# A change to a kernel

A Trainium2 kernel in raw Bass. Each change is traced through the code before it is run; then its result is given, and at the end why.

## The inputs

From the reference program:

~~~python
D_MODEL = 1024
BATCH = 1
SEQ = 256
DEPTH = 2
EPS = 1e-6
D_FF = 2816
CONV_WIDTH = 4
D_RG = D_MODEL // 2
RG_BLOCKS = 8
RG_C = 8.0
ML_HEADS = 4
D_ML = D_MODEL // 2
ML_HEAD_DIM = D_ML // ML_HEADS
ML_CHUNK = 128
D_AB_IN = 2 * D_RG + 4 * D_ML + 2 * ML_HEADS
NSA_HEADS = 16
NSA_GROUPS = 4
NSA_HEAD_DIM = 64
NSA_KV = NSA_GROUPS * NSA_HEAD_DIM
NSA_WIDTH = NSA_HEADS * NSA_HEAD_DIM
CMP_BLOCK = 32
CMP_STRIDE = 16
CMP_HIDDEN = 256
SEL_BLOCK = 64
SEL_TOPN = 8
WINDOW = 256
NSA_QBLOCK = 64
NSA_BRANCHES = 3
D_NSA_IN = NSA_WIDTH + 6 * NSA_KV + NSA_BRANCHES * NSA_HEADS
FORCED_SCORE = 1e6
N_EVEN = (DEPTH + 1) // 2
N_ODD = DEPTH // 2
DEPTH_2 = 1
CTX_LEN = 256
GRID_W = 64
POOL_WINDOWS = (2, 4, 8, 16)
POOL_WIDTH = D_MODEL // 2
POOL_GROUP = POOL_WIDTH // len(POOL_WINDOWS)
RET_HEADS = 4
RET_DK = 128
RET_DV = 256
RET_CHUNK = 128
ROPE_BASE = 10000.0
QK_WIDTH = RET_HEADS * RET_DK
V_WIDTH = RET_HEADS * RET_DV
OFF_POOL = 0
OFF_Q = OFF_POOL + POOL_WIDTH
def setup_inputs(seed=0):
    out = dict(first_inputs(seed))
    for name, value in second_inputs(seed + 1).items():
        if name != "x":
            out[name + "_2"] = value
    return out
def setup_inputs(seed=0):
    import zlib
    import numpy as np
    out = dict(_drawn_inputs(seed))
    spreads = {}
    factors = {'rg_b_r': 27.541,
     'rg_b_i': 8.0,
     'ml_conv_b': 5.144,
     'ml_b_i': 64.0,
     'nsa_pe_k': 8.0,
     'nsa_k_b1': 39.263,
     'nsa_v_b1': 7.943,
     'nsa_b_gate': 4.309,
     'norm_mix_g_2': 7.103,
     'norm_ffn_g_2': 36.376,
     'pool_scale_2': 3.134,
     'ret_norm_g_2': 24.036,
     'final_g_2': 7.757}
    for name, (base, spread) in spreads.items():
        noise = np.random.default_rng([zlib.crc32(name.encode()), seed]).standard_normal(out[name].shape)
        drawn = base * np.exp(spread * noise) if base else spread * noise
        out[name] = __import__('jax').numpy.asarray(drawn.astype(out[name].dtype))
    for name, factor in factors.items():
        out[name] = (out[name] * factor).astype(out[name].dtype)
    return out
~~~

## The kernel

This version passes the check below. Parts that the changes do not touch are left out, as marked.

~~~python
import concourse.bass as bass
from concourse import mybir
import numpy as np
from contextlib import ExitStack
F32 = mybir.dt.float32
F32R = mybir.dt.float32r
F16 = mybir.dt.float16
U32 = mybir.dt.uint32
ALU = mybir.AluOpType
ACT = mybir.ActivationFunctionType
AX = mybir.AxisListType
P = 128
# ... lines 13 to 29 left out
PEER_HEADS, PEER_KEYS, PEER_TOPK = 8, 128, 16
# ... lines 31 to 78 left out
class Modulation:
# ... lines 80 to 108 left out
    def make_rows(self, act, part):
        at = list(COLUMNS).index(part) + 1
# ... lines 111 to 118 left out
    def column(self, dve, n, part):
        rows = self.cond_rows(part)
        if n == COLUMNS[part][0]:
            dve.wait_ge(*self.rows_made.at(list(COLUMNS).index(part) + 1))
# ... lines 123 to 239 left out
class Kernel:
    def __init__(self, nc, dram, out):
# ... lines 242 to 258 left out
        self.R = keep("R", T)
# ... lines 260 to 268 left out
        self.first, self.tiles = 0, 0
        self.retired, self.blocks, self.update, self.closing = [], ExitStack(), None, None
# ... lines 271 to 311 left out
    def arena(self, tag, whole=False):
# ... lines 313 to 322 left out
    def highs(self, n):
        return sum(i not in WHOLE for i in range(self.first, n + 1))
    def before(self, n):
        split = [i for i in range(self.first, n) if i not in WHOLE]
# ... lines 327 to 332 left out
    def released_at(self, n, loop=0):
        return self.released.sem, loop + (n - self.first + 1)
    def need(self, pe, n, loop=0):
        i = n - self.first
# ... lines 337 to 340 left out
    def need_half(self, pe, n, loop=0):
        i = n - self.first
# ... lines 343 to 346 left out
    def make_high(self, act, n, loop=0):
        i = n - self.first
# ... lines 349 to 353 left out
        cut = slice(0, self.width(n))
        self.nc.scalar.activation(self.parts(n)[0][:, cut], self.raw_slot(n)[:, cut], ACT.Copy).then_inc(self.high_done.sem, 1)
    def make_lows(self, pool, used_end):
        end = min(used_end + SPLIT, self.first + self.tiles)
        def low(n, loop=0):
            high, low_ = self.parts(n)
            if n in WHOLE:
                if n > self.first and n - 1 not in WHOLE:
                    pool.wait_ge(self.low_done.sem, n - self.first)
# ... lines 363 to 383 left out
    def loads(self, sp, used_end, end=None):
        end = end or min([used_end + SPLIT + RAW, self.first + self.tiles] + [w + RAW for w in WHOLE if w >= used_end])
        stream = self.dram["stream"]
        def load(n, index, loop=0):
            i = n - self.first
# ... lines 389 to 395 left out
        while n < end:
            turns = (end - n) // RAW
            if n - self.first >= RAW and turns >= 2 and not any(n - RAW <= i < n + turns * RAW for i in WHOLE):
# ... lines 399 to 584 left out
    def ffn(self, g0, gain, part, beside=None, skip=0, early=None):
        nc, ps = self.nc, self.psum
        v_, s_ = nc.vector, nc.scalar
        first = g0 == self.first
# ... lines 589 to 596 left out
        h0 = tuple(Arena(nc, f"ffn{g0}first{n}", self.ring_end + 4 * skip + at, self.keep)("h", 2 * T, dt=F32R)
# ... lines 598 to 600 left out
        N = FFN_GROUPS
# ... lines 602 to 611 left out
        def _(sp):
            if beside:
                beside.sync(sp)
            if first:
# ... lines 616 to 629 left out
        def _(pool):
            if first:
# ... lines 632 to 635 left out
        def _(pe):
            def gate_up(i, second, loop):
                n = tile_b(i) if second else tile_a(i)
                fine = first and i == 0
# ... lines 640 to 642 left out
                for k in range(4):
# ... lines 644 to 646 left out
                    if first and i == 1 and kk == 3:
# ... lines 648 to 673 left out
            def group(i, loop=0):
                gate_up(i, 0, loop)
                gate_up(i, 1, loop)
                if i == 1 and not first:
# ... lines 678 to 682 left out
            if not first:
# ... lines 684 to 686 left out
            if first:
                pe.wait_ge(*self.ident_here.at(16))
            with pe.Fori(0, TURNS) as turns:
                if first:
# ... lines 691 to 699 left out
        def _(act):
            if first:
# ... lines 702 to 721 left out
            if not first:
                self.make_high(act, g0 + 2)
                self.banked_squares_act(act, sq)
            def step(i, loop=0):
                h = h0 if i == 0 else hs[i % 2]
                self.make_high(act, self.ahead(tile_a(i)), loop)
                if i == 0:
                    if first:
                        self.make_high(act, self.ahead(tile_b(i)))
                    self.root_act(act, 4)
                    if not first:
# ... lines 733 to 743 left out
            if first:
# ... lines 745 to 755 left out
        def _(dve):
            if first:
# ... lines 758 to 801 left out
            if first:
# ... lines 803 to 805 left out
            for turn in range(TURNS):
                for i in (2, 3):
# ... lines 808 to 810 left out
                    if first:
# ... lines 812 to 817 left out
        if first:
# ... lines 819 to 826 left out
        self.update, self.closing = ("half", 4, None), tile_d(N - 1)
# ... lines 828 to 834 left out
    def mm(self, out, lhsT, rhs, start, stop):
        if isinstance(lhsT, (tuple, list)):
# ... lines 837 to 887 left out
        self.waited, self.owed = set(), 0
# ... lines 889 to 966 left out
        def over(name, at, n, parts=P, dt=F32):
# ... lines 968 to 1368 left out
        self.update, self.closing = ("one", 4, None), G + AB_OUT[3]
# ... lines 1370 to 1385 left out
    def nsa(self):
# ... lines 1387 to 1399 left out
        XP = [[work(f"cmpX{i}{n}", (64 + m) * 8).rearrange("p (w j) -> p w j", j=8) for m, n in enumerate(("first", "second"))]
# ... lines 1401 to 1433 left out
        before = lambda n: max([m for m in range(n) if BANK[m] == BANK[n]], default=-1)
# ... lines 1435 to 1814 left out
        self.update, self.closing = ("one", 4, None), G + 17
# ... lines 1816 to 1875 left out
        S = at("S", 72, 2048).rearrange("p (s h e) -> p s h e", s=2, h=4)
# ... lines 1877 to 2301 left out
        self.update, self.closing = ("gate", 4, self.modT[:, 16:24, 0]), G + OUT + 3
    def peer(self):
# ... lines 2304 to 2306 left out
        N = PEER_KEYS
# ... lines 2308 to 2310 left out
        PICKS = PEER_HEADS * PEER_TOPK // 2
# ... lines 2312 to 2317 left out
        O1 = side("O1", 16 * P)
        third = Arena(nc, "peerS3", side.at, a_at)
        third = [third(n, D, dt=F32R) for n in ("high", "low")]
        side.at += 16 * P * 4
        side = Arena(nc, "peerS2", side.at, a_at)
        xraw = side("raw", 3 * D).rearrange("p (s n) -> p s n", s=3)
        GT, I1T, I2T = (side(n, T) for n in ("GT", "I1T", "I2T"))
        SCALE, LOW_ACT = 2.0 ** 14, 3
        GA = side("GA", 4 * 2 * DENSE, dt=F32R).rearrange("p (b t) -> p b t", b=4)
        iota = side("iota", P)
        cell = lambda n: GA[:, n % 4, :]
        cells = lambda p: GA[:, p % 2 * 2:p % 2 * 2 + 2, :]
        MAIN_HIGH, PACKED, MAIN_LOW = slice(0, P), slice(P, 2 * P), slice(2 * P, 3 * P)
        after = Arena(nc, "peerA", a_at, self.keep)
        A = after("A", N * DENSE).rearrange("p (n t) -> p n t", t=DENSE)
        rows = [after(f"row{i}", D) for i in range(4)]
        raw_more = [after(f"raw{i}", D) for i in range(2)]
        after.at = self.ring_end + 32 * 1024 + 46 * 1024 + 64
        apart = after("apart", 2 * CHUNK * PICKED).rearrange("p (b n t) -> p b n t", b=2, n=CHUNK)
        row_of, place_of = (after(name, PICKS, dt=U32) for name in ("row_of", "place_of"))
        acts, share = after("acts", PICKS), after("share", PICKS)
        token = after("token", 8)
        raw_more.append(apart.rearrange("p b n t -> p (b n t)"))
        aside = nc.dram_tensor("aside", [P, N, PICKED], F32, kind="Internal").ap()
        last_tile = Arena(nc, "peerL", a_at, self.keep)("last", 2 * D, dt=F32R).rearrange("p (s n) -> p s n", s=2)
        last_raw = Arena(nc, "peerLR", a_at + 8192, self.keep)("raw", 2 * D).rearrange("p (s n) -> p s n", s=2)
        raw_place, raw_count, raw_before = [], [], []
        for m in range(2 * N - 2):
            deep = 3 if m < 96 else 5 if m < N + 13 else 6
            place = (m - (0 if m < 96 else 96 if m < N + 13 else N + 13)) % deep
            raw_before.append(max((k for k in range(m) if raw_place[k] == place), default=None))
            raw_count.append(raw_place.count(place) + 1)
            raw_place.append(place)
        def raw_of(m):
            if m >= 2 * N - 2:
                return last_raw[:, m % 2, :]
            s = raw_place[m]
            return xraw[:, s, :] if s < 3 else raw_more[s - 3]
        def halves_of(m, part):
            if m == 2 * N - 1:
                return last_tile[:, part, :]
            place = m % 2 if m < N else (m - N) % 5
            if place >= 3:
                return self.xT[part].rearrange("p k t -> p (k t)")[:, (place - 3) * D:(place - 2) * D]
            return third[part] if place == 2 else (high, low)[part][:, place, :]
        raw_cells = lambda p: ps[p % 2 + (2 if p < 2 else 0)][:, 0:2 * DENSE].rearrange("p (b t) -> p b t", b=2)
        at = lambda name, kb, cols: Arena(nc, f"peerT_{name}", self.ring_end + 1024 * kb - 64 * (kb >= 16), self.keep)(name, cols)
        keys = at("keys", 0, TILE)
        mod.rows = [at(f"row{i}", 8 + 2 * i, 512) for i in range(2)]
        small = at("small", 12, 32)
        jot_, bias = small[:, 0:16], small[:, 16:24]
        xs = at("xs", 16, KD * T).rearrange("p (k t) -> p k t", k=KD)
        qT = at("qT", 16, 16 * T).rearrange("p (c t) -> p c t", c=16)
        rank = Arena(nc, "peerR", self.ring_end + 32 * 1024, self.ring_end + 32 * 1024 + 46 * 1024 + 64)
        sc = rank("sc", 32 * P).rearrange("p (r n) -> p r n", r=32)
        spare = rank("spare", 8 * P).rearrange("p (r n) -> p r n", r=8)
        cand = rank("cand", 4 * 256).rearrange("p (r n) -> p r n", r=4)
        cspare = rank("cspare", 4 * 256).rearrange("p (r n) -> p r n", r=4)
        eq = rank("eq", 4 * 256).rearrange("p (r k j) -> p r k j", r=4, k=16)
        val = rank("val", 512).rearrange("p (r k) -> p r k", r=32)
        idx = rank("idx", 512, dt=U32).rearrange("p (r k) -> p r k", r=32)
        idf = rank("idf", 512).rearrange("p (r k) -> p r k", r=32)
        best, weight, i1, i2, hi, lo = (rank(n, 256).rearrange("p (r k) -> p r k", r=16)
                                        for n in ("best", "weight", "i1", "i2", "hi", "lo"))
        pos = rank("pos", 256, dt=U32).rearrange("p (r k) -> p r k", r=16)
        posh = rank("posh", 256, dt=U32).rearrange("p (r k) -> p r k", r=16)
        sm = rank("sm", 16)
        experts = self.dram["experts"]
        done, freed, here, sdone, sfree, xhigh, xlow = self.counters("pr_done", "pr_freed", "pr_here", "pr_scores", "pr_sfreed",
                                                                    "pr_xhigh", "pr_xlow")
        stored, here_iota, here_final, gate_made = self.counters("out_written", "pr_iota", "pr_final_g", "pr_gate_made")
        tk1, tk2, tk3, tk4, tk5, shifted = self.counters("tk_sub", "tk_exp", "tk_ready", "tk_turned", "tk_T", "tk_shifted")
        (last_high,) = self.counters("ex_last_high")
        loaded = self.counters(*(f"ex_loaded{i}" for i in range(6)), "ex_loaded_last0", "ex_loaded_last1")
        def tile_here(m):
            if m >= 2 * N - 2:
                return loaded[6 + m % 2].at(16)
            return loaded[raw_place[m]].at(16 * raw_count[m])
        made_high, made_low, used = self.counters("ex_high", "ex_low", "ex_used")
        low_right, low_left = self.counters("ex_low_right", "ex_low_left")
# ... lines 2398 to 2406 stand in the diff
            if m < SHARED:
                return m >= HELP_AT and m % 2 == 0
            return n < FIRST_PICK or n < LAST_PICK and (n - FIRST_PICK) % 7 in (2, 4, 6)
        def low_made(m, h):
            if h and m >= SHARED:
                return low_right.at(m - SHARED + 1)
            mine = sum(left_on_dve(i) for i in range(m + 1))
            if not h and left_on_dve(m):
                return low_left.at(mine)
            return made_low.at((2 * m + h + 1 if m < SHARED else SHARED + m + 1) - mine)
        counted, shared, row_used, moved_up, folded = self.counters("pk_counted", "pk_shared", "pk_row_used", "pk_moved", "pk_folded")
        row_here = self.counters(*(f"pk_row{i}" for i in range(4)))
        acts_here = self.counters(*(f"pk_acts{i}" for i in range(2)))
        aside_here = self.counters("pk_aside0", "pk_aside1")
        picked_sum = self.banks[:, 2 * 512:4 * 512]
        gelued, upmult = self.counters("ex_gelu", "ex_up_weighted")
        wrows, wmm, wcopied, wmult = self.counters("w_rows", "w_product", "w_copied", "w_multiplied")
        whit, wlow, wpart = self.counters("w_hit", "w_low_rows", "w_low_part")
        gah, gal, gr, gc = self.counters("ex_ga_high", "ex_ga_low", "ex_gate_row", "ex_gate")
        (scaled,) = self.counters("pr_x_scaled")
        @self.block.gpsimd
        def _(pool):
            self.make_lows(pool, N_TILES)
            pool.wait_ge(*done.at(8))
            self.clear_retired()
        xturned, xcopied, banked, weighed, tailed, meaned, root2, inverted, finaled, ended_act, ended_dve, last_low = self.counters(
            "out_x_turned", "out_x", "out_product", "out_sum", "out_square", "out_mean", "out_root",
            "out_inverse", "out_gained", "out_high_half", "out_low_half", "ex_last_low")
        xt = self.x.rearrange("p k t -> p (k t)").rearrange("p (t h d) -> p t h d", t=TT, h=2)
        x_rows = self.x.rearrange("p k t -> p (k t)").rearrange("p (t d) -> p t d", t=TT)
        X_AT = 108
        squares, rstd = self.stat[:, 16:21], self.stat[:, 21:23]
        PIECES = [(1, slice(0, 512)), (1, slice(512, 1024)), (0, slice(0, 512)), (0, slice(512, 768)), (0, slice(768, 1024))]
        ORDER = (1, 0)
        final, spill = O1[:, D:2 * D], rows[2]
        units = Arena(nc, "peerU", units_at, units_at + 4 * TILE * 2)
        uhigh, ulow, ucol = (units(n, 16 * P, dt=F16).rearrange("p (q n) -> p q n", q=16) for n in ("high", "low", "col"))
        GL, GH = units("GL", T), units("GH", T, dt=F16)
        hits = [ps[4 + i][:, :].rearrange("p (j n) -> p j n", j=4) for i in range(2)]
        counts = ps[6][:, 0:P]
        jot_bank = ps[7][:, 0:16]
        gain_bank = ps[0][:, :]
        def weighted(n):
            return min(max(8 * ((n - N0) // 2), 0), DENSE)
        @self.block.sync
        def _(sp):
            sp.wait_ge(*self.added.at(KD))
            sp.dma_start(jot_, self.dram["iota"][:, 0:16]).then_inc(here.sem, 16)
            sp.dma_start(bias, self.dram["ada_b"][:, 40:48]).then_inc(here.sem, 16)
            sp.dma_start(keys, self.dram["stream"][N_TILES]).then_inc(here.sem, 16)
            self.loads(sp, N_TILES)
            self.need(sp, G_QUERY + 3)
            for m in range(2 * N):
                if m in (2 * N - 24, 2 * N - 18):
                    last = 2 * N - 2 if m == 2 * N - 24 else 2 * N - 1
                    sp.wait_ge(*gal.at(12))
                    sp.dma_start(raw_of(last), experts[last % N, :, D:]).then_inc(loaded[6 + last % 2].sem, 16)
                if m >= 2 * N - 2:
                    continue
                before = raw_before[m]
                if raw_place[m] == 5 and raw_count[m] == 1:
                    for b in range(2):
                        sp.wait_ge(*aside_here[b].at(16 * N // CHUNK // 2))
                if before is not None:
                    for h in range(2):
                        sp.wait_ge(*low_made(before, h))
                half = slice(0, D) if m < N else slice(D, 2 * D)
                sp.dma_start(raw_of(m), experts[m % N, :, half]).then_inc(loaded[raw_place[m]].sem, 16)
                c = (m - 4) // CHUNK - 1
                if 0 <= c < N // CHUNK and (m - 4) % CHUNK == 0:
                    sp.wait_ge(*gelued.at(CHUNK * (c + 1)))
                    sp.dma_start(aside[:, CHUNK * c:CHUNK * (c + 1), :], apart[:, c % 2]).then_inc(aside_here[c % 2].sem, 16)
                if m == 3:
                    sp.wait_ge(*done.at(16))
                    sp.dma_start(iota, self.dram["iota"]).then_inc(here_iota.sem, 16)
                if m == N + 16:
                    sp.wait_ge(*gc.at(2))
                    sp.dma_start(final, self.dram["final_g"].partition_broadcast(P).rearrange("p a d -> p (a d)")
                                 ).then_inc(here_final.sem, 16)
            for i, t in enumerate(ORDER):
                for h in (1, 0):
                    sp.wait_ge(*(ended_act, ended_dve)[h].at(i + 1))
                    sp.dma_start(self.out[0, t * P:(t + 1) * P, h * 512:(h + 1) * 512], xt[:, t, h, :]).then_inc(stored.sem, 16)
            sp.wait_ge(*stored.at(64))
        @self.block.gpsimd
        def _(pool):
            for m in range(2 * N):
                for h in range(2):
                    if m < 2 * N - 1 and not (left_on_dve(m) if h == 0 else m >= SHARED):
                        cut = slice(h * 512, (h + 1) * 512)
                        pool.wait_ge(*made_high.at(2 * m + h + 1))
                        if picks_at(m - SHARED):
                            pool.wait_ge(*low_made(m - 1, 1))
                        g_.tensor_tensor(halves_of(m, 1)[:, cut], raw_of(m)[:, cut], halves_of(m, 0)[:, cut].bitcast(F32),
# ... lines 2501 to 2518 stand in the diff
                                          bass.IndirectOffsetOnAxis(row_of[:, i:i + 1], 0)).then_inc(row_here[i % 4].sem, 16)
            pool.wait_ge(*here_final.at(16))
            for i, t in enumerate(ORDER):
                pool.wait_ge(*tailed.at(2 * i + 1))
                g_.tensor_tensor(xt[:, t, 0, :], xt[:, t, 0, :], final[:, 0:512], ALU.mult).then_inc(finaled.sem, 1)
        @self.block.tensor
        def _(pe):
            def scores(b):
                pe.wait_ge(*freed.at(4 * b + 4))
                if b >= 2:
                    pe.wait_ge(*sfree.at(2 * b - 2))
                for t in range(TT):
                    for j in range(4):
                        c = 4 * b + j
                        last = self.mm(ps[4 + 2 * (b % 2) + t][:, j * P:(j + 1) * P], qT[:, c, t * P:(t + 1) * P],
                                       keys[:, c * P:(c + 1) * P], True, True)
                    last.then_inc(sdone.sem, 1)
            def up(n, halves=range(2)):
                if n >= 2:
                    pe.wait_ge(*gelued.at(n - 1))
                    if weighted(n - 2):
                        pe.wait_ge(*upmult.at(n - 3 - N0))
                for h in halves:
                    pe.wait_ge(*low_made(n, h))
                    for k in range(4 * h, 4 * h + 4):
                        last = self.product(ps[n % 2][:, 0:T], [u[:, n % 2, k * P:(k + 1) * P] for u in (high, low)],
                                            [x[:, k, :] for x in self.xT], k == 0, k == KD - 1)
                    last.then_inc(used.sem, 1)
            def quad(q):
                if q % 2 == 0:
                    pe.wait_ge(*wrows.at(q + 2))
                    if q:
                        pe.wait_ge(*wcopied.at(q))
                        pe.wait_ge(*wmult.at(q))
                    pe.wait_ge(*wlow.at(q + 2))
                for j in range(4):
                    o, out = 4 * (q % 4) + j, ps[2 + q % 2][:, j * P:(j + 1) * P]
                    nc.tensor.matmul(out, uhigh[:, o, :], ucol[:, o, :], start=True, stop=False)
                    last = nc.tensor.matmul(out, ulow[:, o, :], ucol[:, o, :], start=False, stop=True)
                last.then_inc(wmm.sem, 1)
            def down(n):
                m = N + n
                pe.wait_ge(*gal.at(n // 2 + 1))
                for h in range(2):
                    pe.wait_ge(*low_made(m, h))
                    main(n, h, n == 0, False)
                    packed(n, h, n == 0, False).then_inc(used.sem, 1)
            def main(n, h, start, stop):
                return self.product(ps[4 + h][:, :], [cell(n)[:, part] for part in (MAIN_HIGH, MAIN_LOW)],
                                    [halves_of(N + n, i)[:, h * 512:(h + 1) * 512] for i in range(2)], start, stop)
            def packed(n, h, start, stop):
                for i in range(2):
                    last = nc.tensor.matmul(ps[6 + h][:, :], cell(n)[:, PACKED], halves_of(N + n, i)[:, h * 512:(h + 1) * 512],
                                            start=start and i == 0, stop=stop and i == 1)
                return last
            for k in range(KD):
                pe.wait_ge(*self.squared.at(k // 2 + 1))
                last = nc.tensor.matmul(ps[4][:, 0:T], self.ones, xs[:, k, :], start=k == 0, stop=k == KD - 1)
            last.then_inc(self.summed.sem, 1)
            pe.wait_ge(*mod.moved.at(2))
            for i in range(2):
                mod.product(pe, ps[6 + i], G + 2 * i)
            w = self.ring_tile(pe, G_QUERY, 0)
            for k in range(KD):
                pe.wait_ge(*xlow.at(k + 1))
                for n in range(2):
                    last = self.mm(ps[n][:, 0:T], self.cut(w, slice(None), slice(k * 256 + n * P, k * 256 + (n + 1) * P)),
                                   self.cut(self.xT, slice(None), k), k == 0, k == KD - 1)
                    if k == KD - 1:
                        last.then_inc(done.sem, 1)
            self.give_back(0)
            for i in range(2):
                mod.turn(pe, i, ps[6 + i], mod.rows[i])
            for n in range(2, 16):
                if n >= 4:
                    pe.wait_ge(*freed.at(n - 3))
                self.stationary_cols(ps[n % 4][:, 0:T], self.ring_tile(pe, G_QUERY, n // 2), n % 2, self.xT).then_inc(done.sem, 1)
                if n % 2:
                    self.give_back(n // 2)
                if n % 4 == 0:
# ... lines 2599 to 2654 left out
        def _(act):
# ... lines 2656 to 2774 left out
            for n in range(N):
# ... lines 2776 to 2779 left out
                if n == LAST_PICK - 1:
                    act.wait_ge(*row_used.at(PICKS))
# ... lines 2782 to 2811 left out
        def _(dve):
# ... lines 2813 to 2829 left out
            def index_picked():
# ... lines 2831 to 2840 left out
                for half, cut in ((upper, slice(0, PICKS)), (lower, slice(PICKS, 2 * PICKS))):
# ... lines 2842 to 2945 left out
            for n in range(N0, N):
                if weighted(n):
                    weigh_up(n)
                if n + 2 < SHARED and left_on_dve(n + 2):
# ... lines 2950 to 2980 left out
            for n in range(N):
                m = SHARED + n
# ... lines 2983 to 3046 left out
def build(nc, dram, out, first=0, tiles=N_TILES):
    k = Kernel(nc, dram, out)
    k.first = k.next_load = k.next_low = first
# ... lines 3050 to 3092 left out
def nsa_q_order():
    order = []
    for c in range(8):
        for g in (2 * (c // 4), 2 * (c // 4) + 1):
            head = 4 * g + c % 4
            order += list(range(head * NSA_DH, (head + 1) * NSA_DH))
# ... lines 3099 to 3223 left out
~~~

## The check

Each version is built for the chip and then run in the instruction-level simulator with its race detector on. The run must end, and the outputs must be finite and agree with the reference within bounds. A version can fail by a data race, a semaphore race, a deadlock, NaN or inf, wrong values, a read of memory that it has not written, or a refusal by the build. The simulator fills memory that was never written with NaN and refuses most reads of bytes that still belong to an earlier tile.

## Change 1, to the kernel above

~~~diff
--- before.py
+++ after.py
@@ -2398,9 +2398,9 @@
         SHARED, FIRST_PICK, LAST_PICK, HELP_AT = N + 2, 11, 122, 98
         pick_at = lambda i: FIRST_PICK + 7 * i // 4
         picks_at = lambda n: [i for i in range(PICKS) if pick_at(i) == n]
-        rows_at = lambda n: list(range(4)) if n == 1 else [i for i in range(4, PICKS) if pick_at(i) - 5 == n]
+        rows_at = lambda n: [i for i in range(PICKS) if (2 * i - 8 if i < 4 else pick_at(i) - 5) == n]
         def places_at(n):
-            first = {3: range(0, 4), 4: range(4, 8)}
+            first = {2: range(0, 4), 3: range(4, 8)}
             return first.get(n, [i for i in range(8, PICKS) if pick_at(i - 8) - 4 == n])
         def left_on_dve(m):
             n = m - SHARED
@@ -2501,18 +2501,19 @@
                                          ALU.subtract).then_inc(made_low.sem, 1)
                 if m == 8:
                     g_.iota(token[:, 0:1].bitcast(U32), [[1, 1]], base=0, channel_multiplier=1).then_inc(counted.sem, 1)
-                if m < N:
+                if m < N - 8:
                     continue
-                if m == SHARED + 3:
+                if m == N - 8:
                     pool.wait_ge(*shared.at(1))
+                if m == N + 2:
                     for b in range(2):
                         pool.wait_ge(*aside_here[b].at(16 * N // CHUNK // 2))
-                for i in places_at(m - SHARED):
+                for i in places_at(m - N if m < N + 4 else m - SHARED):
                     if i >= 16 and i % 8 == 0:
                         pool.wait_ge(*shared.at(i // 8))
                     g_.indirect_dma_start(acts[:, i:i + 1], None, aside.rearrange("p n (t o) -> (p n t) o", o=1),
                                           bass.IndirectOffsetOnAxis(place_of[:, i:i + 1], 0)).then_inc(acts_here[i // 8 % 2].sem, 16)
-                for i in rows_at(m - SHARED):
+                for i in rows_at(m - N if m < N else m - SHARED):
                     if i >= 4:
                         pool.wait_ge(*row_used.at(i - 3))
                     g_.indirect_dma_start(rows[i % 4], None, experts.rearrange("n p (h d) -> (n p h) d", h=2),
~~~

### Trace

1. The hunks, in order.
 - `rows_at`: rows 0 to 3 move from argument 1 to arguments -8, -6, -4, -2. It touches `rows[0..3]` and `row_here[0..3]`.
 - `places_at`: the keys of the first two groups go from 3, 4 to 2, 3. It touches `acts` columns 0 to 7 and `acts_here[0]`.
 - GpSimd loop: the `continue` bound falls from `m < N` to `m < N - 8`.
 - GpSimd loop: `shared.at(1)` is waited at m = N - 8, and the two `aside_here` waits move from m = SHARED + 3 to m = N + 2.
 - The arguments become `m - N if m < N + 4 else m - SHARED` for places and `m - N if m < N else m - SHARED` for rows.

2. Constants. `N = PEER_KEYS` = 128, `SHARED = N + 2` = 130, and `PICKS` = 8·16//2 = 64. `pick_at(i)` = 11 + 7i//4, so pick_at(0) = 11, pick_at(3) = 16, pick_at(4) = 18, pick_at(7) = 23 and pick_at(63) = 121. The old code issued rows 0 to 3 at m = 131, places 0 to 3 at m = 133 and places 4 to 7 at m = 134, each once.

3. Does the moved `aside_here` wait close a cycle? The last store of `aside` is issued by SP when (m - 4)//CHUNK - 1 reaches N/CHUNK - 1, which is SP trip m = 132. SP's load 132 sits in place (132 - 96) % 5 = 1, whose previous user is 127, so SP waits for `low_made(127)`. SP trips 128 to 131 need the lows of 123 to 126. GpSimd makes its share of those before it reaches m = 130. The store also needs `gelued.at(128)`, hence `up(127)` on TensorE, which asks for `low_made(127, h)` again. Load 130 has previous user 125, so `made_high` for 130 can also come. No cycle shows in the printed lines.

4. Does the earlier `shared.at(1)` wait at m = 120 hang? Its increment is in VectorE lines that are left out. GpSimd holds lows 121 and later behind it, and VectorE's loop from `N0` may wait on the products that use them. Whether `index_picked` comes before that loop is not decided by the printed lines. Its definition stands before the loop, which proves nothing about the call. This stays open and is not counted.

5. Are the source indices ready for the earlier row gathers? They are issued in trip m = 120 and later, after the `shared.at(1)` wait that formerly guarded the first places gather. The old rows gather at m = 131 had no printed wait on `shared` before it, but the left-out increment could cover both tables. For `row_of` the new order is at least as strict as the old one on that semaphore.

6. Is the early write of `rows` a clash of memory? `rows` follow `A` in the `peerA` arena. `raw_more` comes after them at separate bytes, and the `apart` buffer starts at its own address. `spill = rows[2]` is a later use. No printed allocation places another m = 120 buffer on these bytes, though the lines that set `a_at` are left out.

7. The row schedule by hand. For m < 128 the argument is m - 128.
 - m = 120: -8, so i = 0.
 - m = 122: -6, so i = 1.
 - m = 124: -4, so i = 2.
 - m = 126: -2, so i = 3.
 - m = 127: -1, none.
 At m = 128 the test `m < N` is false and the argument becomes 128 - 130 = -2. The predicate `2 * i - 8` for i = 3 is -2 again. So i = 3 is issued a second time. m = 129 gives -1, none. m = 143 gives 13 = pick_at(4) - 5, so row 4 comes once, and from there the list is regular.

8. What orders the second gather into `rows[3]` after the first? The guard is `if i >= 4: pool.wait_ge(*row_used.at(i - 3))`, and i = 3 skips it. Between m = 126 and m = 128 GpSimd waits on `made_high` and perhaps `low_made`, neither of which covers a gather's `row_here`. Both DMAs write the same 128 rows of `rows[3]`. The Trainium skill's DMA page states that two DMAs through the same engine or queue are not ordered in their writes, and only the completion semaphore orders them. Nobody waits for it here. This is a write against a write that nothing orders.

9. The consequence for the count. Row 3 and its copy add 16 + 16 = 32 to `row_here[3]`. Row 7, issued at argument pick_at(7) - 5 = 18 (m = 148), is the second proper user of the semaphore and would formerly have brought it to 32. The reader's wait is left out, but a count of 16 per gather would let it pass on the copy alone, with row 7 still landing in `rows[3]`.

10. The place schedule by hand. For m < 132 the argument is m - 128: m = 130 gives 2, so i = 0 to 3, and m = 131 gives 3, so i = 4 to 7. At m = 132 the argument is 132 - 130 = 2, so i = 0 to 3 again. At m = 133 it is 3, so i = 4 to 7 again. m = 134 gives 4, and the default list needs pick_at(i - 8) - 4 = 4, none. The first regular group is at 7 (m = 137), i = 8.

11. Is this second set guarded? `if i >= 16 and i % 8 == 0` is false for all eight, and the `aside_here` wait at m = 130 concerns only the source. `acts` columns 0 to 7 are each written twice without a completion wait between, and `acts_here[0]` receives 256 instead of 128 from the first group. A wait for eight gathers at 128 can be met by a mixture of both sets, so a reader of `acts` may run while the copies still write. That is also a semaphore fault, later in time than step 8.

12. Values: both copies fetch the same bytes, so the simulator need not show wrong numbers at the duplicates themselves. The race detector judges by ordering. The earliest certain fault is the pair of gathers into `rows[3]` at m = 126 and m = 128, followed by the `acts` pairs and the shifted counts of `row_here[3]` and `acts_here[0]`. A data race is forecast. A semaphore race is the nearest alternative, since both duplicate sets raise counters that have waiters, and the unseen place of `index_picked` leaves a small chance of a hang.

Verdict before the run: it fails with a data race (chance of passing: 5 in 100).

### Result

The version failed with a data race.

~~~text
RaceCondition: Single-core race (core 0)
WRITE(peerA_row3_11240) without proper synchronization with prior op WRITE(peerA_row3_11240) that updates pk_row3 to 16, but this WRITE only waited on pk_row3 >= 0 since its last clear or decrement (4 increments before that are not counted). Both are SDMA packets (numbered per (queue, engine) ring, over the whole run, in the order their producers registered them): prior is packets on SWDGE queue 0 (qPoolDynamic) engines 0,1,2,3,4,5,6,7,8,9,10,11,12,13,14,15 (#3 on engine 0); current is packets on SWDGE queue 0 (qPoolDynamic) engines 0,1,2,3,4,5,6,7,8,9,10,11,12,13,14,15 (#4 on engine 0): same  [cut]
Prior Instruction I-12631 :  PL DMACopy out=[dt.float32@peerA_row3_11240_set:[[1024, 128], [1, 1024]]] in=[dt.float32@in_experts_set:[[1024, 32768], [1, 1024]], dt.uint32@peerA_row_of_11244_set+3:[[64, 128], [1, 1]], R[Pool_last_index_12629]] queue=qPoolDynamic mode=Copy oob_is_err=True cce_op=AluOpType.bypass single_packet=False ant_dge_precooked=False  update:S[pk_row3]+=16
Current Instruction I-12640 :  PL DMACopy out=[dt.float32@peerA_row3_11240_set:[[1024, 128], [1, 1024]]] in=[dt.float32@in_experts_set:[[1024, 32768], [1, 1024]], dt.uint32@peerA_row_of_11244_set+3:[[64, 128], [1, 1]], R[Pool_last_index_12638]] queue=qPoolDynamic mode=Copy oob_is_err=True cce_op=AluOpType.bypass single_packet=False ant_dge_precooked=False  update:S[pk_row3]+=16
~~~

## Trying a fix

Step 7 found it: I-12631 and I-12640 both gather index column 3 into `rows[3]`, packets #3 and #4, at m = 126 and 128, with `pk_row3` waited only to 0. Step 10's repeated places share the slip. Each schedule needs one argument that never repeats, hence `m - SHARED` throughout.

~~~diff
--- before.py
+++ after.py
@@ -2399,7 +2399,7 @@
         pick_at = lambda i: FIRST_PICK + 7 * i // 4
         picks_at = lambda n: [i for i in range(PICKS) if pick_at(i) == n]
-        rows_at = lambda n: [i for i in range(PICKS) if (2 * i - 8 if i < 4 else pick_at(i) - 5) == n]
+        rows_at = lambda n: [i for i in range(PICKS) if (2 * i - 10 if i < 4 else pick_at(i) - 5) == n]
         def places_at(n):
-            first = {2: range(0, 4), 3: range(4, 8)}
+            first = {0: range(0, 4), 1: range(4, 8)}
             return first.get(n, [i for i in range(8, PICKS) if pick_at(i - 8) - 4 == n])
         def left_on_dve(m):
@@ -2509,10 +2509,10 @@
                     for b in range(2):
                         pool.wait_ge(*aside_here[b].at(16 * N // CHUNK // 2))
-                for i in places_at(m - N if m < N + 4 else m - SHARED):
+                for i in places_at(m - SHARED):
                     if i >= 16 and i % 8 == 0:
                         pool.wait_ge(*shared.at(i // 8))
                     g_.indirect_dma_start(acts[:, i:i + 1], None, aside.rearrange("p n (t o) -> (p n t) o", o=1),
                                           bass.IndirectOffsetOnAxis(place_of[:, i:i + 1], 0)).then_inc(acts_here[i // 8 % 2].sem, 16)
-                for i in rows_at(m - N if m < N else m - SHARED):
+                for i in rows_at(m - SHARED):
                     if i >= 4:
                         pool.wait_ge(*row_used.at(i - 3))
~~~

With `m - SHARED`, rows 0 to 3 fall once at m = 120, 122, 124, 126 and places 0 to 7 once at m = 130 and 131; later groups are unchanged, so `row_here` and `acts_here` regain their counts. The failed run got past `shared.at(1)`. The `aside_here` wait at m = 130 has not been shown passed: the printed lines close no cycle, but left-out ScalarE or VectorE waits could. A pass is likely. Chance of passing: 83 in 100.

The patched version passed the check.

By the printed expressions each early gather is issued once, and the check passed with the `aside_here` waits at m = 130 completing in the simulator; it was not run on a chip. The patch cures the fault and gives up nothing of the change. "needs one argument that never repeats" is too strong: -1, at m = 127 and 129 before the patch, selects nothing. The places hunk was not tested alone. The forecast's doubt rested on left-out waits.

## Why change 1 failed

The deciding rule comes from the message and the Trainium skill's DMA page: two DMA writes on one queue are not ordered by the queue itself, and here the first's completion semaphore is not waited for before the second is issued. Before the change, `m - SHARED` took each value once and so issued each gather once, which is why the first four rows needed no `row_used` guard.

On a chip the named pair writes equal bytes, so it alone changes no value. The extra 16 does harm: the earlier kernel passed with one gather per use, so absent a clear the reader of row 7 can ask for at most 32, which row 3 and its copy already supply. Row 7 may then be read while still landing. Not run on a chip.

The trace in hindsight. The forecast before the first run was right. Step 7 decided it and step 8 supplied the missing order; the message confirms both.

One detail in step 8 is false: "perhaps `low_made`". For m = 126 to 128, `picks_at` gets -4 to -2 and is empty, because `pick_at` starts at 11, so only `made_high` is waited for.

The patched version keeps `shared.at(1)` at m = 120 and the `aside_here` waits at m = 130, which settles the hang doubts of steps 3 and 4 for the simulator. Steps 4, 5, 6 and 9 rested partly on left-out lines.

The second fault, of steps 10 and 11, is absent from the patched version: m = 132 and 133 give the arguments 2 and 3, where no place matches once the first two groups have the keys 0 and 1. No message names that pair.

To carry over. When a loop that issues DMAs selects its work by an argument whose offset changes at a boundary, list the arguments on both sides and check that no item is selected twice, then recount the semaphore that each issue raises.
